# A change to a kernel

A Trainium2 kernel in Tile. Each change is traced through the code before it is run; then its result is given, and at the end why.

## The inputs

From the reference program:

~~~python
D_MODEL = 1024
BATCH = 1
SEQ = 2048
DEPTH = 1
HEAD_DIM = 64
N_MIXERS = 4
GROUP_WIDTH = D_MODEL // N_MIXERS
GROUP_HEADS = GROUP_WIDTH // HEAD_DIM
CHUNK = 128
POOL_WINDOWS = (2, 4, 8, 16)
POOL_GROUPS = len(POOL_WINDOWS)
POOL_GROUP_DIM = GROUP_WIDTH // POOL_GROUPS
WINDOW = 128
SWA_Q_HEADS = GROUP_HEADS
SWA_KV_HEADS = 2
SWA_GROUP = SWA_Q_HEADS // SWA_KV_HEADS
SB_HEADS = GROUP_HEADS
SB_BLOCK = 128
N_BUCKETS = 32
MAX_DISTANCE = 128
D_FF = ((8 * D_MODEL // 3 + 255) // 256) * 256
EPS = 1e-6
IN_SIZES = (GROUP_WIDTH, GROUP_WIDTH, GROUP_WIDTH,
            GROUP_WIDTH, SWA_KV_HEADS * HEAD_DIM, SWA_KV_HEADS * HEAD_DIM,
            GROUP_WIDTH, GROUP_WIDTH, GROUP_WIDTH)
D_IN = sum(IN_SIZES)
kernel_name = "hybrid_parallel_headgroup_trunk"
_first_inputs = setup_inputs
_narrow_inputs = setup_inputs
~~~

The reference program's inputs, by name, type and shape:

~~~text
x: float32 [1, 2048, 1024]
w_in: float32 [1, 1024, 2048]
w_out: float32 [1, 1024, 1024]
sgu_w: float32 [1, 4, 128, 128]
sgu_b: float32 [1, 4, 128]
pool_w: float32 [1, 4, 64, 64]
pool_scale: float32 [1, 256]
swa_sinks: float32 [1, 4]
rel_bias: float32 [32, 4]
mix_out_gain: float32 [1, 1024]
norm_mix: float32 [1, 1024]
norm_ffn: float32 [1, 1024]
w_gate_up: float32 [1, 1024, 5632]
w_down: float32 [1, 2816, 1024]
norm_final: float32 [1024]
~~~

## The kernel

This version passes the check below. Parts that the changes do not touch are left out, as marked.

~~~python
import math
from contextlib import ExitStack
import numpy as np
import concourse.bass as bass
import concourse.tile as tile
from concourse import mybir
F32 = mybir.dt.float32
F32R = mybir.dt.float32r
AF = mybir.ActivationFunctionType
ALU = mybir.AluOpType
PSUM = bass.MemoryType.PSUM
P = 128
T = 2048
D = 1024
# ... lines 15 to 17 left out
HD = 64
CH = 512
NCH = T // CH
NB = T // P
SUB = 256
NS = T // SUB
# ... lines 24 to 31 left out
def _constants():
    c = {}
    c["ident"] = np.eye(P, dtype=np.float32)
    c["ones"] = np.ones((P, P), np.float32)
    c["stack"] = np.concatenate([np.eye(HD, dtype=np.float32)] * 2, 0)
# ... lines 37 to 40 left out
    oh = np.zeros((32, 384), np.float32)
    oh[b[inside], j[inside]] = 1.0
    c["onehot"] = oh
# ... lines 44 to 47 left out
    for g in range(4):
        rows = slice((g % 2) * HD, (g % 2) * HD + HD)
# ... lines 50 to 54 left out
def _layout(inputs):
# ... lines 56 to 61 left out
    def cols(*ranges):
        return np.concatenate([w[:, :, lo:lo + n] for lo, n in ranges], 2)
    cm = [cols((o, P)) for o in (D_K, D_Q, B_IN, B_IN + P, D_K + P, D_Q + P, C_K, C_Q, C_Q + P)]
    a["w_cm"] = np.stack(cm, 0)
    a["w_v"] = cols((D_V, 256), (C_V, P))
    a["w_a"] = cols((A_U, 512))
# ... lines 68 to 84 left out
def build(nc, tc, A, upto=9):
    with ExitStack() as top:
        _build(nc, tc, A, top, upto)
def _build(nc, tc, A, top, upto):
    V, S, G = nc.vector, nc.scalar, nc.gpsimd
    def load(out, in_):
        nc.sync.dma_start(out, in_)
    const = top.enter_context(tc.tile_pool(name="const", bufs=1))
    dram = top.enter_context(tc.tile_pool(name="dram", bufs=1, space=bass.MemoryType.DRAM))
    yd = [dram.tile([CH, D], F32, name=f"yd{c}") for c in range(NCH)]
    vd = [dram.tile([CH, 256], F32, name=f"vd{c}") for c in range(NCH)]
    x2d = [dram.tile([CH, D], F32, name=f"x2d{c}") for c in range(NCH)]
    biasd = dram.tile([4, P, 384], F32, name="biasd")
    ident = const.tile([P, P], F32, name="ident")
    load(ident, A["c_ident"])
    ones = const.tile([P, P], F32, name="ones")
    load(ones, A["c_ones"])
    mhalf = const.tile([P, 16], F32, name="mhalf")
    G.memset(mhalf, -0.5)
    gmix = const.tile([P, KT], F32, name="gmix")
    load(gmix, A["norm_mix"])
    rx = const.tile([P, NB], F32, name="rx")
    def rstd(out, ss, n, pool):
        k = ss.shape[-1]
        t = pool.tile([P, k], F32, name="rs_t", tag=f"rs{k}", bufs=2)
        V.tensor_scalar(t, ss, 1.0 / n, EPS, op0=ALU.mult, op1=ALU.add)
# ... lines 111 to 118 stand in the diff
        for t in tfix:
            G.memset(t[:, CH:CH + 1], 1.0)
# ... lines 121 to 127 stand in the diff
                for i in range(2):
                    b = 2 * s + i
                    xt = pp.tile([P, D], F32, name="xt", tag="raw")
# ... lines 131 to 137 stand in the diff
                nc.tensor.matmul(bc[:, i * P:(i + 1) * P], ones, dg, start=True, stop=True)
            rbc = pp.tile([P, SUB], F32, name="rbc")
            S.copy(rbc, bc[:, :SUB])
            out = []
            for q in range(2):
                xr = pp.tile([P, 4, SUB], F32, name="xr", tag="raw")
                load(xr, A["xT"][q * CH:(q + 1) * CH, tok].rearrange("(k p) t -> p k t", p=P))
# ... lines 145 to 151 stand in the diff
            return out
        def split_w(pp, src, n, name):
            w = pp.tile([P, 2, KT, n], F32R, name=name, bufs=1)
            per = min(KT, D // n) if D % n == 0 else 2
            for k in range(0, KT, per):
                raw = pp.tile([P, per, n], F32, name="wraw", tag="raw")
                load(raw, src[:, k:k + per])
                S.copy(w[:, 0, k:k + per], raw)
                G.tensor_tensor(w[:, 1, k:k + per], raw, w[:, 0, k:k + per].bitcast(F32), op=ALU.subtract)
            return w
        def proj_cm(h, w):
            ps = psum.tile([P, CH], F32, name="ps", tag="mm")
            o = ps[:, :SUB]
            for k in range(KT):
                hk = h[k // 4][:, k % 4]
                nc.tensor.matmul(o, w[:, 0, k], hk[:, 0], start=k == 0, stop=False)
                nc.tensor.matmul(o, w[:, 0, k], hk[:, 1], start=False, stop=False)
                nc.tensor.matmul(o, w[:, 1, k], hk[:, 0], start=False, stop=k == KT - 1)
            return o
        def proj_tm(h, w, n, i):
            ps = psum.tile([P, CH], F32, name="ps", tag="mm")
            o = ps[:, :n]
            t = slice(i * P, (i + 1) * P)
            for k in range(KT):
                hk = h[k // 4][:, k % 4, :, t]
                nc.tensor.matmul(o, hk[:, 0], w[:, 0, k], start=k == 0, stop=False)
                nc.tensor.matmul(o, hk[:, 0], w[:, 1, k], start=False, stop=False)
                nc.tensor.matmul(o, hk[:, 1], w[:, 0, k], start=False, stop=k == KT - 1)
            return o
        def dup_q(ps, outs, cols):
            for h in range(2):
                q = outs[h]
                r = slice(h * HD, h * HD + HD)
                o = slice((1 - h) * HD, (1 - h) * HD + HD)
                S.copy(q[r, 0, cols], ps[r])
                V.tensor_tensor(q[r, 1, cols], ps[r], q[r, 0, cols].bitcast(F32), op=ALU.subtract)
                S.copy(q[o, 0, cols], ps[r])
                V.tensor_tensor(q[o, 1, cols], ps[r], q[r, 0, cols].bitcast(F32), op=ALU.subtract)
        def stack_k(ps, outs):
            for h in range(2):
                r = slice(h * HD, h * HD + HD)
                o = slice((1 - h) * HD, (1 - h) * HD + HD)
                S.copy(outs[h][r], ps[r])
                V.tensor_tensor(outs[h][o], ps[r], outs[h][r].bitcast(F32), op=ALU.subtract)
        def put_v(b, src):
            src = src.rearrange("p (h d) -> p h d", h=2)
            S.copy(vstack[:, b, :, 0:HD], src)
# ... lines 199 to 257 stand in the diff
        def store_y(s, lo, hi, tile_):
            half = slice((s % 2) * SUB, (s % 2 + 1) * SUB)
            load(yd[s // 2][half, lo:hi].rearrange("(b p) d -> p b d", p=P), tile_)
        def mixer_c(pp):
            sinks = pp.tile([P, 4], F32, name="sinks", bufs=1)
            load(sinks, A["swa_sinks"].broadcast_to([P, 4]))
            bias = pp.tile([P, 4, 256], F32, name="bias", bufs=1)
# ... lines 265 to 297 stand in the diff
                        zv = z.rearrange("p (h k) -> p h k", h=2)
                        for hd in range(2):
                            for u in range(2):
                                nc.tensor.matmul(zv[:, hd, lo:], q[hd][:, u, i * P:(i + 1) * P],
                                                 ck[g][:, i * P + lo:i * P + 256], start=u == 0, stop=u == 1)
                        V.scalar_tensor_tensor(lg[:, i, 2 * g:2 * g + 2, lo:], zv[:, :, lo:], 0.125,
# ... lines 304 to 309 stand in the diff
                V.tensor_tensor(nm, nm, sk, op=ALU.max)
                es = pp.tile([P, 2, 4], F32, name="es", tag="es")
                V.tensor_tensor(es, sk, nm, op=ALU.subtract)
                V.tensor_scalar(nm, nm, -1.0, None, op0=ALU.mult)
                S.activation(es, es, AF.Exp)
                su = pp.tile([P, 2, 4], F32, name="su", tag="su")
                for i in range(2):
                    for hd in range(4):
                        S.activation(lg[:, i, hd, :], lg[:, i, hd, :], AF.Exp, bias=nm[:, i, hd:hd + 1],
                                     accum_out=su[:, i, hd:hd + 1])
                V.tensor_tensor(su, su, es, op=ALU.add)
                V.reciprocal(su, su)
                yc = pp.tile([P, 2, 4, HD], F32, name="yc", tag="yc")
                for i in range(2):
# ... lines 324 to 330 stand in the diff
                            nc.tensor.transpose(tr[:, u * P:(u + 1) * P], lg[:, i, hd, u * P:(u + 1) * P], ident)
                        et = pp.tile([P, 256], F32, name="et", tag="et", bufs=3)
# ... lines 333 to 340 stand in the diff
                store_y(s, 512, 768, yc.rearrange("p b h d -> p b (h d)"))
            make_bias()
            return swa
        def mixer_a(pp):
            sgw = pp.tile([P, 4, P], F32, name="sgw", bufs=1)
            load(sgw, A["sgu_wT"])
            G.affine_select(out=sgw, in_=sgw, pattern=[[0, 4], [1, P]], compare_op=ALU.is_ge, fill=0.0, base=0,
                            channel_multiplier=-1)
            sgb = pp.tile([P, 4], F32, name="sgb", bufs=1)
            load(sgb, A["sgu_bT"])
            def gelu(ps, out):
                xs = pp.tile([P, 512], F32, name="xs", tag="ga")
                S.copy(xs, ps)
                q = pp.tile([P, 512], F32, name="gq", tag="gb")
                G.tensor_tensor(q, xs, xs, op=ALU.mult)
                V.tensor_scalar(q, q, 0.044715, 1.0, op0=ALU.mult, op1=ALU.add)
                G.tensor_tensor(q, q, xs, op=ALU.mult)
                S.activation(q, q, AF.Sigmoid, scale=GELU_C)
                G.tensor_tensor(out, q, xs, op=ALU.mult)
            def sgu(s, h, w):
                u = pp.tile([P, 2, 256], F32, name="u", tag="u")
# ... lines 362 to 367 stand in the diff
                    gv = g[:, 256:].rearrange("p (h d) -> p h d", h=4)
                    mu = pp.tile([P, 4], F32, name="mu", tag="mu")
                    V.tensor_reduce(mu, gv, axis=mybir.AxisListType.X, op=ALU.add)
                    V.tensor_scalar(mu, mu, -1.0 / HD, None, op0=ALU.mult)
                    mb = mu.rearrange("p (h o) -> p h o", o=1).broadcast_to([P, 4, HD])
                    V.tensor_tensor(gv, gv, mb, op=ALU.add)
                    sq = pp.tile([P, 256], F32, name="sq", tag="sq")
                    G.tensor_tensor(sq, g[:, 256:], g[:, 256:], op=ALU.mult)
                    vs = pp.tile([P, 4], F32, name="vs", tag="vs")
                    V.tensor_reduce(vs, sq.rearrange("p (h d) -> p h d", h=4), axis=mybir.AxisListType.X, op=ALU.add)
                    rv = pp.tile([P, 4], F32, name="rv", tag="rv")
                    rstd(rv, vs, HD, pp)
                    rb = rv.rearrange("p (h o) -> p h o", o=1).broadcast_to([P, 4, HD])
# ... lines 381 to 387 stand in the diff
                store_y(s, 0, 256, u)
            return sgu
        def mixer_b(pp):
            poolw = pp.tile([P, 2, P], F32, name="poolw", bufs=1)
            V.memset(poolw, 0.0)
            for g in range(4):
                r = slice((g % 2) * HD, (g % 2) * HD + HD)
                load(poolw[r, g // 2, r], A["pool_w"][g])
            pscale = pp.tile([P, 256], F32, name="pscale", bufs=1)
            load(pscale, A["pool_scale"].broadcast_to([P, 256]))
            pinv = pp.tile([P, 2], F32, name="pinv", bufs=1)
            load(pinv, A["c_inv"])
            phead = pp.tile([P, 2, 16], F32, name="phead", bufs=1)
            load(phead, A["c_head"])
            hist = [pp.tile([P, 16], F32, name=f"hist{t}", bufs=1) for t in range(2)]
            for t in range(2):
                V.memset(hist[t], 0.0)
            def pool(s, h, ws):
                yb = pp.tile([P, 2, 256], F32, name="yb", tag="yb")
# ... lines 407 to 412 stand in the diff
                    if s < NS - 1:
                        V.tensor_copy(hist[t], xs[:, SUB:])
                    cur = xs
                    sums = []
                    for step in ([1, 2] if t == 0 else [1, 2, 4, 8]):
                        nx = pp.tile([P, W], F32, name="pnx", tag="pb", bufs=3)
                        lo = 2 * step - 1
                        V.tensor_tensor(nx[:, lo:], cur[:, lo:], cur[:, lo - step:W - step], op=ALU.add)
                        sums.append(nx)
                        cur = nx
                    pl = pp.tile([P, SUB], F32, name="pl", tag="pc", bufs=1)
                    for half, sm in ((0, sums[-2]), (1, sums[-1])):
                        r = slice(half * HD, half * HD + HD)
                        V.scalar_tensor_tensor(pl[r], sm[r, 16:], pinv[r, t:t + 1], xs[r, 16:],
                                               op0=ALU.mult, op1=ALU.subtract)
# ... lines 428 to 434 stand in the diff
                    sc = pscale[:, t * P:(t + 1) * P].rearrange("p (o d) -> p o d", o=1).broadcast_to([P, 2, P])
                    V.tensor_tensor(yb[:, :, t * P:(t + 1) * P], o[:, :SUB].rearrange("p (i d) -> p i d", i=2), sc,
# ... lines 437 to 515 stand in the diff
                load(y, yd[b // 4][(b % 4) * P:(b % 4 + 1) * P, :])
                xr = op.tile([P, D], F32, name="xres", tag="xres")
                load(xr, A["x"][rows, :])
                ss = op.tile([P, 4], F32, name="oss", tag="oss")
                for m in range(4):
                    junk = op.tile([P, 256], F32, name="ojunk", tag="ojunk", bufs=1)
                    S.activation(junk, y[:, m * 256:(m + 1) * 256], AF.Square, accum_out=ss[:, m:m + 1])
                r = op.tile([P, 4], F32, name="orr", tag="orr")
                rstd(r, ss, 256, op)
                for m in range(4):
                    V.tensor_scalar(y[:, m * 256:(m + 1) * 256], y[:, m * 256:(m + 1) * 256], r[:, m:m + 1], None,
                                    op0=ALU.mult)
                yT = op.tile([P, KT, 2, P], F32R, name="yT", tag="yT")
                for half in range(2):
                    tr = psum.tile([P, CH], F32, name="ytr", tag="tr")
                    for k in range(4):
                        kk = half * 4 + k
                        nc.tensor.transpose(tr[:, k * P:(k + 1) * P], y[:, kk * P:(kk + 1) * P], ident)
                    trv = tr.rearrange("p (k t) -> p k t", k=4)
                    ks = slice(half * 4, half * 4 + 4)
                    S.copy(yT[:, ks, 0, :], trv)
                    V.tensor_tensor(yT[:, ks, 1, :], trv, yT[:, ks, 0, :].bitcast(F32), op=ALU.subtract)
                for half in range(2):
                    cs = slice(half * CH, (half + 1) * CH)
                    ps = psum.tile([P, CH], F32, name="ops", tag="mm")
                    for k in range(KT):
                        nc.tensor.matmul(ps, yT[:, k, 0, :], wo[k][:, 0, cs], start=k == 0, stop=False)
# ... lines 543 to 549 stand in the diff
        gffn = fp.tile([P, D], F32, name="gffn", bufs=1)
        load(gffn, A["norm_ffn"].broadcast_to([P, D]))
        gfin = fp.tile([P, D], F32, name="gfin", bufs=1)
        load(gfin, A["norm_final"].broadcast_to([P, D]))
        TB = 1024
        NT = TB // P
        def fsplit(src, n=D):
            raw = fp.tile([P, n], F32, name="fraw", tag="fraw", bufs=3)
            load(raw, src)
            w = fp.tile([P, 2, n], F32R, name="fw", tag="fw", bufs=6)
            S.copy(w[:, 0], raw)
            G.tensor_tensor(w[:, 1], raw, w[:, 0].bitcast(F32), op=ALU.subtract)
            return w
        def rnorm(xa, g, out, junk):
            ss = fp.tile([P, 1], F32, name="fss", tag="fss")
            S.activation(junk, xa, AF.Square, accum_out=ss)
            r = fp.tile([P, 1], F32, name="fr", tag="fr")
            rstd(r, ss, D, fp)
            V.scalar_tensor_tensor(out, xa, r, g, op0=ALU.mult, op1=ALU.mult)
        for blk in range(T // TB):
            xa = []
            hT = fp.tile([P, KT, 2, TB], F32R, name="hT", tag="hT", bufs=1)
            for i in range(NT):
                b = blk * NT + i
                x = fp.tile([P, D], F32, name="xa", tag="xa", bufs=NT)
                load(x, x2d[b // 4][(b % 4) * P:(b % 4 + 1) * P, :])
                xa.append(x)
                h2 = fp.tile([P, D], F32, name="h2", tag="h2", bufs=1)
                rnorm(x, gffn, h2, h2)
                for half in range(2):
                    tr = psum.tile([P, CH], F32, name="htr", tag="dn")
                    for k in range(4):
                        kk = half * 4 + k
                        nc.tensor.transpose(tr[:, k * P:(k + 1) * P], h2[:, kk * P:(kk + 1) * P], ident)
                    trv = tr.rearrange("p (k t) -> p k t", k=4)
                    ks = slice(half * 4, half * 4 + 4)
                    t = slice(i * P, (i + 1) * P)
                    S.copy(hT[:, ks, 0, t], trv)
                    V.tensor_tensor(hT[:, ks, 1, t], trv, hT[:, ks, 0, t].bitcast(F32), op=ALU.subtract)
            acts = []
            for f in range(NF):
                pss = []
                for u in range(2):
                    w = fsplit(A["w_gu"][f, :, u].rearrange("p k m -> p (k m)"))
                    pair = [psum.tile([P, CH], F32, name="gu", tag=f"gu{u}") for _ in range(2)]
                    for k in range(KT):
                        sl = slice(k * P, (k + 1) * P)
# ... lines 597 to 600 left out
                    pss.append(pair)
                a = fp.tile([P, 2, TB], F32R, name="act", tag="act", bufs=3)
                for n in range(2):
                    cs = slice(n * CH, (n + 1) * CH)
                    sg = fp.tile([P, CH], F32, name="sg", tag="sg")
                    S.activation(sg, pss[0][n], AF.Sigmoid)
                    V.tensor_tensor(sg, pss[0][n], sg, op=ALU.mult)
                    V.tensor_tensor(sg, pss[1][n], sg, op=ALU.mult)
                    S.copy(a[:, 0, cs], sg)
                    V.tensor_tensor(a[:, 1, cs], sg, a[:, 0, cs].bitcast(F32), op=ALU.subtract)
                acts.append((a, fsplit(A["w_down"][f * P:(f + 1) * P, :])))
                if len(acts) == 2 or f == NF - 1:
                    for i in range(NT):
                        t = slice(i * P, (i + 1) * P)
                        for n in range(2):
                            cs = slice(n * CH, (n + 1) * CH)
                            ps = psum.tile([P, CH], F32, name="dn", tag="dn")
                            m = [(a[:, ai, t], w[:, wi, cs]) for a, w in acts for ai, wi in ((0, 0), (0, 1), (1, 0))]
                            for q, (l, rr) in enumerate(m):
                                nc.tensor.matmul(ps, l, rr, start=q == 0, stop=q == len(m) - 1)
                            V.tensor_tensor(xa[i][:, cs], ps, xa[i][:, cs], op=ALU.add)
                    acts = []
            for i in range(NT):
                o = fp.tile([P, D], F32, name="fo", tag="h2", bufs=1)
                rnorm(xa[i], gfin, o, o)
                load(A["out"][blk * TB + i * P:blk * TB + (i + 1) * P, :], o)
def kernel(**inputs):
    import concourse.bacc as bacc
    from concourse.bass_utils import run_bass_kernel_spmd
    arrays = _layout(inputs)
    nc = bacc.Bacc("TRN2", target_bir_lowering=False, num_devices=1)
    A = {n: nc.dram_tensor("in_" + n, v.shape, mybir.dt.from_np(v.dtype), kind="ExternalInput").ap()
         for n, v in arrays.items()}
    A["out"] = nc.dram_tensor("out_0", (T, D), F32, kind="ExternalOutput").ap()
    with tile.TileContext(nc) as tc:
        build(nc, tc, A)
    r = run_bass_kernel_spmd(nc, [{"in_" + n: v for n, v in arrays.items()}], core_ids=[0])
    return r.results[0]["out_0"].reshape(1, T, D)
~~~

## The check

Each version is built for the chip and then run in the instruction-level simulator with its race detector on. The run must end, and the outputs must be finite and agree with the reference within bounds. A version can fail by a data race, a semaphore race, a deadlock, NaN or inf, wrong values, a read of memory that it has not written, or a refusal by the build. The simulator fills memory that was never written with NaN and refuses most reads of bytes that still belong to an earlier tile. Tile gives a tile its slot at its first write; tiles of one tag take their slots in the order in which the code first writes them, while other ready work may be reordered; a deadlock over slots is found when the kernel is built.

## Change 1, to the kernel above

~~~diff
--- before.py
+++ after.py
@@ -111,8 +111,9 @@
         G.tensor_tensor(out, t, mhalf[:, :k], op=ALU.pow)
     with ExitStack() as ph1:
         psum = ph1.enter_context(tc.tile_pool(name="psum1", bufs=2, space=PSUM))
-        c1 = ph1.enter_context(tc.tile_pool(name="c1", bufs=1, side="left"))
-        sb = ph1.enter_context(tc.tile_pool(name="sb", bufs=2, side="left"))
+        ph1sb = ExitStack()
+        c1 = ph1sb.enter_context(tc.tile_pool(name="c1", bufs=1, side="left"))
+        sb = ph1sb.enter_context(tc.tile_pool(name="sb", bufs=2, side="left"))
         stack = c1.tile([P, HD], F32, name="stack")
         load(stack, A["c_stack"])
         tfix = [c1.tile([P, CH + 1], F32, name=f"tfix{i}") for i in range(3)]
@@ -121,7 +122,7 @@
         tcount = [0]
         kstack = [c1.tile([P, T], F32R, name=f"kstack{h}") for h in range(2)]
         vstack = c1.tile([P, NB, 2, P], F32R, name="vstack")
-        def make_h(s, pp, first):
+        def make_h(s, pp, first, hb=4):
             tok = slice(s * SUB, (s + 1) * SUB)
             if first:
                 ss = pp.tile([P, 2], F32, name="ss")
@@ -131,7 +132,7 @@
                     load(xt, A["x"][b * P:(b + 1) * P, :])
                     S.activation(xt, xt, AF.Square, accum_out=ss[:, i:i + 1])
                 rstd(rx[:, 2 * s:2 * s + 2], ss, D, pp)
-            bc = psum.tile([P, CH], F32, name="bc", tag="mm")
+            bc = psum.tile([P, CH], F32, name="bc", tag="ms", bufs=1)
             for i in range(2):
                 dg = pp.tile([P, P], F32, name="dg")
                 V.tensor_scalar(dg, ident, rx[:, 2 * s + i:2 * s + i + 1], None, op0=ALU.mult)
@@ -145,7 +146,7 @@
                 for k in range(4):
                     V.scalar_tensor_tensor(xr[:, k], xr[:, k], gmix[:, 4 * q + k:4 * q + k + 1], rbc,
                                            op0=ALU.mult, op1=ALU.mult)
-                h = pp.tile([P, 4, 2, SUB], F32R, name="h", tag="h", bufs=4)
+                h = pp.tile([P, 4, 2, SUB], F32R, name="h", tag="h", bufs=hb)
                 S.copy(h[:, :, 0], xr)
                 G.tensor_tensor(h[:, :, 1], xr, h[:, :, 0].bitcast(F32), op=ALU.subtract)
                 out.append(h)
@@ -199,59 +200,71 @@
             V.tensor_tensor(vstack[:, b, :, HD:P], src, vstack[:, b, :, 0:HD].bitcast(F32), op=ALU.subtract)
         def stick(c, pair, q):
             ysb = sb.tile([P, 4, 2, HD], F32, name="ysb", tag="ysb", bufs=1)
-            for h in range(2):
-                acc = psum.tile([P, CH], F32, name="acc", tag="acc")
-                carry = [1.0] * 4
-                first = True
-                for j in range(c, -1, -1):
-                    wq = []
-                    for i in range(4):
-                        n = P * (i + 1) if j == c else CH
-                        c0 = CH - n
-                        z = psum.tile([P, CH], F32, name="z", tag="z")
-                        qs = slice(i * P, (i + 1) * P)
-                        ks = kstack[h][:, j * CH:j * CH + n]
-                        nc.tensor.matmul(z[:, :n], q[h][:, 0, qs], ks, start=True, stop=False)
-                        nc.tensor.matmul(z[:, :n], q[h][:, 1, qs], ks, start=False, stop=True)
-                        t = tfix[tcount[0] % 3]
-                        tcount[0] += 1
-                        S.activation(t[:, c0:CH], z[:, :n], AF.Sigmoid, scale=-0.125)
-                        s = sb.tile([P, CH], F32, name="s", tag="s", bufs=6)
-                        S.activation(s[:, c0:CH], z[:, :n], AF.Sigmoid, scale=0.125)
-                        if j == c:
-                            for tl, fill in ((t, 1.0), (s, 0.0)):
-                                G.affine_select(out=tl[:, CH - P:CH], in_=tl[:, CH - P:CH], pattern=[[-1, P]],
-                                                compare_op=ALU.is_gt, fill=fill, base=0, channel_multiplier=1)
-                        pr = sb.tile([P, CH + 1], F32, name="pr", tag="pr", bufs=3)
-                        V.tensor_tensor_scan(pr[:, c0:][:, ::-1], t[:, c0:][:, ::-1], t[:, c0:][:, ::-1],
-                                             carry[i], op0=ALU.mult, op1=ALU.bypass)
-                        if j > 0:
-                            carry[i] = sb.tile([P, 1], F32, name="cr", tag="cr", bufs=12)
-                            G.tensor_copy(carry[i], pr[:, c0:c0 + 1])
-                        V.tensor_tensor(s[:, c0:], s[:, c0:], pr[:, c0 + 1:], op=ALU.mult)
-                        wq.append(s)
-                    for kb in range(4):
-                        lo = kb if j == c else 0
-                        tr = psum.tile([P, CH], F32, name="tr", tag="tr")
-                        for i in range(lo, 4):
-                            col = (3 - i + kb) * P if j == c else kb * P
-                            nc.tensor.transpose(tr[:, i * P:(i + 1) * P], wq[i][:, col:col + P], ident)
-                        wt = sb.tile([P, 2, CH], F32R, name="wt", tag="wt", bufs=2)
-                        r = slice(lo * P, CH)
-                        S.copy(wt[:, 0, r], tr[:, r])
-                        V.tensor_tensor(wt[:, 1, r], tr[:, r], wt[:, 0, r].bitcast(F32), op=ALU.subtract)
-                        vs = vstack[:, 4 * j + kb, h, :]
-                        nc.tensor.matmul(acc[:, r], vs, wt[:, 0, r], start=first, stop=False)
-                        last = j == 0 and kb == 3
-                        nc.tensor.matmul(acc[:, r], vs, wt[:, 1, r], start=False, stop=last)
-                        first = False
+            acc = [None, None]
+            carry = [[1.0] * 4 for _ in range(2)]
+            def weights(h, j, i, out):
+                n = P * (i + 1) if j == c else CH
+                c0 = CH - n
+                z = psum.tile([P, CH], F32, name="z", tag="z")
+                qs = slice(i * P, (i + 1) * P)
+                ks = kstack[h][:, j * CH:j * CH + n]
+                nc.tensor.matmul(z[:, :n], q[h][:, 0, qs], ks, start=True, stop=False)
+                nc.tensor.matmul(z[:, :n], q[h][:, 1, qs], ks, start=False, stop=True)
+                t = tfix[tcount[0] % 3]
+                tcount[0] += 1
+                S.activation(t[:, c0:CH], z[:, :n], AF.Sigmoid, scale=-0.125)
+                w = sb.tile([P, CH], F32, name="s", tag="s", bufs=8)
+                S.activation(w[:, c0:], z[:, :n], AF.Sigmoid, scale=0.125)
+                if j == c:
+                    for tl, fill in ((t, 1.0), (w, 0.0)):
+                        G.affine_select(out=tl[:, CH - P:CH], in_=tl[:, CH - P:CH], pattern=[[-1, P]],
+                                        compare_op=ALU.is_gt, fill=fill, base=0, channel_multiplier=1)
+                pr = sb.tile([P, CH + 1], F32, name="pr", tag="pr", bufs=3)
+                V.tensor_tensor_scan(pr[:, c0:][:, ::-1], t[:, c0:][:, ::-1], t[:, c0:][:, ::-1],
+                                     carry[h][i], op0=ALU.mult, op1=ALU.bypass)
+                if j > 0:
+                    carry[h][i] = sb.tile([P, 1], F32, name="cr", tag="cr", bufs=12)
+                    G.tensor_copy(carry[h][i], pr[:, c0:c0 + 1])
+                V.tensor_tensor(w[:, c0:], w[:, c0:], pr[:, c0 + 1:], op=ALU.mult)
+                out.append(w)
+            def values(h, j, kb, wq):
+                lo = kb if j == c else 0
+                r = slice(lo * P, CH)
+                tr = psum.tile([P, CH], F32, name="tr", tag="tr")
+                for i in range(lo, 4):
+                    col = (3 - i + kb) * P if j == c else kb * P
+                    nc.tensor.transpose(tr[:, i * P:(i + 1) * P], wq[i][:, col:col + P], ident)
+                wt = sb.tile([P, 2, CH], F32R, name="wt", tag="wt", bufs=2)
+                S.copy(wt[:, 0, r], tr[:, r])
+                V.tensor_tensor(wt[:, 1, r], tr[:, r], wt[:, 0, r].bitcast(F32), op=ALU.subtract)
+                vs = vstack[:, 4 * j + kb, h, :]
+                first = j == c and kb == 0
+                if first:
+                    acc[h] = psum.tile([P, CH], F32, name="acc", tag="acc", bufs=1)
+                nc.tensor.matmul(acc[h][:, r], vs, wt[:, 0, r], start=first, stop=False)
+                nc.tensor.matmul(acc[h][:, r], vs, wt[:, 1, r], start=False, stop=j == 0 and kb == 3)
+            def finish(h):
                 accs = sb.tile([P, CH], F32, name="accs", tag="accs", bufs=1)
-                S.copy(accs, acc)
-                yp = psum.tile([P, CH], F32, name="yp", tag="acc")
+                S.copy(accs, acc[h])
+                yp = psum.tile([P, CH], F32, name="yp", tag="ms", bufs=1)
                 for i in range(4):
                     nc.tensor.matmul(yp[:, i * HD:(i + 1) * HD], accs[:, i * P:(i + 1) * P], stack,
                                      start=True, stop=True)
                 S.copy(ysb[:, :, h, :], yp[:, :4 * HD].rearrange("p (i d) -> p i d", d=HD))
+            groups = [(h, j) for h in range(2) for j in range(c, -1, -1)]
+            prev = None
+            for g in groups + [None]:
+                wq = []
+                for i in range(4):
+                    if g:
+                        weights(*g, i, wq)
+                        yield 0.45
+                    if prev:
+                        values(*prev[0], i, prev[1])
+                        yield 0.9
+                if prev and prev[0][1] == 0:
+                    finish(prev[0][0])
+                prev = (g, wq)
             col = 768 + pair * P
             load(yd[c][:, col:col + P].rearrange("(b p) d -> p b d", p=P),
                  ysb.rearrange("p b h d -> p b (h d)"))
@@ -265,33 +278,39 @@
             def make_bias():
                 rb = pp.tile([32, 4], F32, name="rb", tag="rb", bufs=1)
                 load(rb, A["rel_bias"])
-                oh = pp.tile([32, 384], F32, name="oh", tag="oh", bufs=1)
+                work = pp.tile([P, 4, 512], F32, name="bwork", tag="lg")
+                oh = work[:32, 0, :384]
                 load(oh, A["c_onehot"])
-                om = pp.tile([P, 384], F32, name="om", tag="om", bufs=1)
+                om = work[:, 1, :384]
                 load(om, A["c_outside"].broadcast_to([P, 384]))
                 for h in range(4):
-                    lh = pp.tile([32, P], F32, name="lh", tag="lh", bufs=1)
+                    lh = work[:32, 2, :P]
                     V.tensor_copy(lh, rb[:, h:h + 1].broadcast_to([32, P]))
-                    bp = psum.tile([P, CH], F32, name="bp", tag="mm")
+                    bp = psum.tile([P, CH], F32, name="bp", tag="ms", bufs=1)
                     nc.tensor.matmul(bp[:, :384], lh, oh, start=True, stop=True)
-                    bs = pp.tile([P, 384], F32, name="bs", tag="bs", bufs=1)
+                    bs = work[:, 3, :384]
                     V.tensor_tensor(bs, bp[:, :384], om, op=ALU.add)
                     load(biasd[h], bs)
                     flat = biasd[h].rearrange("p j -> (p j)")
                     load(bias[:, h, :], flat[127:127 + P * 383].rearrange("(p j) -> p j", j=383)[:, :256])
             ck = [pp.tile([P, P + SUB], F32R, name=f"ck{g}", bufs=1) for g in range(2)]
-            cv = pp.tile([P, NB, P], F32, name="cv", bufs=1)
-            for c in range(NCH):
-                load(cv[:, 4 * c:4 * c + 4, :], vd[c][:, P:].rearrange("(b p) d -> p b d", p=P))
-            def swa(s, h, w_k, w_q):
+            def swa(s, pp, w_k, w_q):
+                h = make_h(s, pp, False, 2)
+                yield 0.5
                 if s > 0:
                     for g in range(2):
                         V.tensor_copy(ck[g][:, 0:P], ck[g][:, SUB:].bitcast(F32))
                 stack_k(proj_cm(h, w_k), [ck[g][:, P:] for g in range(2)])
+                yield 2.6
+                cv = pp.tile([P, 3, P], F32, name="cv", tag="cv")
+                if s > 0:
+                    load(cv[:, 0, :], vd[(s - 1) // 2][(1 - s % 2) * SUB + P:(1 - s % 2) * SUB + 2 * P, P:])
+                load(cv[:, 1:3, :], vd[s // 2][(s % 2) * SUB:(s % 2 + 1) * SUB, P:].rearrange("(b p) d -> p b d", p=P))
                 lg = pp.tile([P, 2, 4, 256], F32, name="lg", tag="lg")
                 for g in range(2):
                     q = [pp.tile([P, 2, SUB], F32R, name="cq", tag="cq", bufs=4) for _ in range(2)]
                     dup_q(proj_cm(h, w_q[g]), q, slice(0, SUB))
+                    yield 2.6
                     for i in range(2):
                         lo = P if s == 0 and i == 0 else 0
                         z = psum.tile([P, CH], F32, name="zc", tag="z")
@@ -304,6 +323,7 @@
                                                bias[:, 2 * g:2 * g + 2, lo:], op0=ALU.mult, op1=ALU.add)
                         if lo:
                             V.memset(lg[:, i, 2 * g:2 * g + 2, :lo], NEG)
+                        yield 0.5
                 nm = pp.tile([P, 2, 4], F32, name="nm", tag="nm")
                 V.tensor_reduce(nm, lg, axis=mybir.AxisListType.X, op=ALU.max)
                 sk = sinks.rearrange("p (o h) -> p o h", o=1).broadcast_to([P, 2, 4])
@@ -324,7 +344,7 @@
                     b = 2 * s + i
                     blocks = [1] if b == 0 else [0, 1]
                     r = slice(blocks[0] * P, 256)
-                    o = psum.tile([P, CH], F32, name="o", tag="mm")
+                    o = psum.tile([P, CH], F32, name="o", tag="ms", bufs=1)
                     for hd in range(4):
                         tr = psum.tile([P, CH], F32, name="trc", tag="tr")
                         for u in blocks:
@@ -333,8 +353,9 @@
                         S.copy(et[:, r], tr[:, r])
                         for u in blocks:
                             nc.tensor.matmul(o[:, hd * HD:(hd + 1) * HD], et[:, u * P:(u + 1) * P],
-                                             cv[:, b - 1 + u, (hd // 2) * HD:(hd // 2 + 1) * HD],
+                                             cv[:, i + u, (hd // 2) * HD:(hd // 2 + 1) * HD],
                                              start=u == blocks[0], stop=u == 1)
+                        yield 0.45
                     ob = o[:, :256].rearrange("p (h d) -> p h d", h=4)
                     sb_ = su[:, i, :].rearrange("p (h o) -> p h o", o=1).broadcast_to([P, 4, HD])
                     V.tensor_tensor(yc[:, i], ob, sb_, op=ALU.mult)
@@ -362,6 +383,7 @@
                 v = pp.tile([P, 2, 256], F32, name="v", tag="v")
                 for i in range(2):
                     ps = proj_tm(h, w, 512, i)
+                    yield 5.2
                     g = pp.tile([P, 512], F32, name="g", tag="gc")
                     gelu(ps, g)
                     V.tensor_copy(u[:, i, :], g[:, 0:256])
@@ -381,7 +403,7 @@
                     V.tensor_tensor(v[:, i, :].rearrange("p (h d) -> p h d", h=4), gv, rb, op=ALU.mult)
                 for hd in range(4):
                     r = slice(hd * HD, (hd + 1) * HD)
-                    m = psum.tile([P, CH], F32, name="m", tag="mm")
+                    m = psum.tile([P, CH], F32, name="m", tag="ms", bufs=1)
                     mv = m[:, :P].rearrange("p (i d) -> p i d", i=2)
                     nc.tensor.matmul(mv, sgw[:, hd, :], v[:, :, r], start=True, stop=True)
                     V.scalar_tensor_tensor(u[:, :, r], mv, sgb[:, hd:hd + 1], u[:, :, r], op0=ALU.add, op1=ALU.mult)
@@ -407,6 +429,7 @@
                 W = SUB + 16
                 for t in range(2):
                     ps = proj_cm(h, ws[t])
+                    yield 2.6
                     xs = pp.tile([P, W], F32, name="pxs", tag="pa")
                     V.tensor_copy(xs[:, 0:16], hist[t])
                     S.copy(xs[:, 16:], ps)
@@ -428,7 +451,7 @@
                         if s == 0:
                             V.tensor_tensor(pl[r, :16], sm[r, 16:32], phead[r, t, :], op=ALU.mult)
                             V.tensor_tensor(pl[r, :16], pl[r, :16], xs[r, 16:32], op=ALU.subtract)
-                    o = psum.tile([P, CH], F32, name="po", tag="mm")
+                    o = psum.tile([P, CH], F32, name="po", tag="ms", bufs=1)
                     for i in range(2):
                         nc.tensor.matmul(o[:, i * P:(i + 1) * P], pl[:, i * P:(i + 1) * P], poolw[:, t, :],
                                          start=True, stop=True)
@@ -437,79 +460,20 @@
                                     op=ALU.mult)
                 store_y(s, 256, 512, yb)
             return pool
-        def new_q():
-            return [sb.tile([P, 2, CH], F32R, name="dq", tag="dq", bufs=4) for _ in range(2)]
-        def phase(name):
-            return tc.tile_pool(name=name, bufs=2, side="right", reuse_waits="tile")
-        with phase("ph0") as pp:
-            w_k = split_w(pp, A["w_cm"][0], P, "w_k")
-            w_q = split_w(pp, A["w_cm"][1], P, "w_q")
-            w_v = split_w(pp, A["w_v"], 384, "w_v")
-            w_b = [split_w(pp, A["w_cm"][2 + t], P, f"w_b{t}") for t in range(2)]
-            pool = mixer_b(pp)
-            for c in range(NCH):
-                q = new_q()
-                for s in (2 * c, 2 * c + 1):
-                    h = make_h(s, pp, True)
-                    tok = slice(s * SUB, (s + 1) * SUB)
-                    half = slice((s % 2) * SUB, (s % 2 + 1) * SUB)
-                    stack_k(proj_cm(h, w_k), [k[:, tok] for k in kstack])
-                    dup_q(proj_cm(h, w_q), q, half)
-                    vt = pp.tile([P, 2, 256], F32, name="vt")
-                    for i in range(2):
-                        ps = proj_tm(h, w_v, 384, i)
-                        put_v(2 * s + i, ps[:, 0:P])
-                        S.copy(vt[:, i, :], ps[:, P:])
-                    load(vd[c][half, :].rearrange("(b p) d -> p b d", p=P), vt)
-                    pool(s, h, w_b)
-                stick(c, 0, q)
-        with phase("ph1") as pp:
-            w_a = split_w(pp, A["w_a"], 512, "w_a")
-            w_k = split_w(pp, A["w_cm"][4], P, "w_k")
-            w_q = split_w(pp, A["w_cm"][5], P, "w_q")
-            sgu = mixer_a(pp)
-            for c in range(NCH):
-                q = new_q()
-                vt = pp.tile([P, 4, P], F32, name="vt", tag="vt")
-                load(vt, vd[c][:, 0:P].rearrange("(b p) d -> p b d", p=P))
-                for i in range(4):
-                    put_v(4 * c + i, vt[:, i, :])
-                for s in (2 * c, 2 * c + 1):
-                    h = make_h(s, pp, False)
-                    tok = slice(s * SUB, (s + 1) * SUB)
-                    half = slice((s % 2) * SUB, (s % 2 + 1) * SUB)
-                    if c == 0:
-                        sgu(s, h, w_a)
-                    stack_k(proj_cm(h, w_k), [k[:, tok] for k in kstack])
-                    dup_q(proj_cm(h, w_q), q, half)
-                    if c > 0:
-                        sgu(s, h, w_a)
-                stick(c, 1, q)
-        with phase("ph2") as pp:
-            w_k = split_w(pp, A["w_cm"][6], P, "w_k")
-            w_q = [split_w(pp, A["w_cm"][7 + g], P, f"w_q{g}") for g in range(2)]
-            swa = mixer_c(pp)
-            for s in range(NS):
-                swa(s, make_h(s, pp, False), w_k, w_q)
-        if upto == 1:
-            with tc.tile_pool(name="dbg", bufs=2, side="right") as dp:
-                for b in range(NB):
-                    t = dp.tile([P, D], F32, name="t")
-                    load(t, yd[b // 4][(b % 4) * P:(b % 4 + 1) * P, :])
-                    load(A["out"][b * P:(b + 1) * P, :], t)
-            return
-        with tc.tile_pool(name="op", bufs=2, side="right", reuse_waits="tile") as op:
+        emitted = [0]
+        def out_proj(op):
             gout = op.tile([P, KT], F32, name="gout", bufs=1)
             load(gout, A["mix_out_gain"])
             wo = []
             for k in range(KT):
-                raw = op.tile([P, D], F32, name="oraw", tag="oraw")
+                raw = op.tile([P, D], F32, name="oraw", tag="oraw", bufs=1)
                 load(raw, A["w_out"][k * P:(k + 1) * P, :])
                 w = op.tile([P, 2, D], F32R, name="wo", tag=f"wo{k}", bufs=1)
                 S.activation(w[:, 0], raw, AF.Copy, scale=gout[:, k:k + 1])
                 V.scalar_tensor_tensor(w[:, 1], raw, gout[:, k:k + 1], w[:, 0].bitcast(F32),
                                        op0=ALU.mult, op1=ALU.subtract)
                 wo.append(w)
+            yield 0.0
             for b in range(NB):
                 rows = slice(b * P, (b + 1) * P)
                 y = op.tile([P, D], F32, name="y", tag="y")
@@ -543,7 +507,121 @@
                         nc.tensor.matmul(ps, yT[:, k, 0, :], wo[k][:, 1, cs], start=False, stop=False)
                         nc.tensor.matmul(ps, yT[:, k, 1, :], wo[k][:, 0, cs], start=False, stop=k == KT - 1)
                     V.tensor_tensor(xr[:, cs], ps, xr[:, cs], op=ALU.add)
+                    yield 5.5
                 load(x2d[b // 4][(b % 4) * P:(b % 4 + 1) * P, :], xr)
+                emitted[0] = b + 1
+        def new_q():
+            return [sb.tile([P, 2, CH], F32R, name="dq", tag="dq", bufs=4) for _ in range(2)]
+        def phase(name):
+            return tc.tile_pool(name=name, bufs=2, side="right", reuse_waits="tile")
+        def drain(gen):
+            for _ in gen:
+                pass
+        def merge(main, fill, ratio):
+            due = 0.0
+            for cost in main:
+                due += cost * ratio
+                while due > 0:
+                    got = next(fill, None)
+                    if got is None:
+                        due = -1e9
+                    else:
+                        due -= got
+        def tokens(s):
+            return slice(s * SUB, (s + 1) * SUB), slice((s % 2) * SUB, (s % 2 + 1) * SUB)
+        q = {}
+        with phase("ph0") as pp:
+            w_k = split_w(pp, A["w_cm"][0], P, "w_k")
+            w_q = split_w(pp, A["w_cm"][1], P, "w_q")
+            w_v = split_w(pp, A["w_v"], 384, "w_v")
+            w_b = [split_w(pp, A["w_cm"][2 + t], P, f"w_b{t}") for t in range(2)]
+            pool = mixer_b(pp)
+            def feed0(c):
+                q[c] = new_q()
+                for s in (2 * c, 2 * c + 1):
+                    h = make_h(s, pp, True)
+                    yield 0.5
+                    tok, half = tokens(s)
+                    stack_k(proj_cm(h, w_k), [k[:, tok] for k in kstack])
+                    yield 2.6
+                    dup_q(proj_cm(h, w_q), q[c], half)
+                    yield 2.6
+                    vt = pp.tile([P, 2, 256], F32, name="vt")
+                    for i in range(2):
+                        ps = proj_tm(h, w_v, 384, i)
+                        put_v(2 * s + i, ps[:, 0:P])
+                        S.copy(vt[:, i, :], ps[:, P:])
+                        yield 3.9
+                    load(vd[c][half, :].rearrange("(b p) d -> p b d", p=P), vt)
+                    yield from pool(s, h, w_b)
+            drain(feed0(0))
+            for c in range(NCH - 1):
+                f = feed0(c + 1)
+                merge(stick(c, 0, q[c]), f, 38.0 / (10.8 * (c + 1)))
+                drain(f)
+        with phase("ph1") as pp:
+            w_a = split_w(pp, A["w_a"], 512, "w_a")
+            w_k = split_w(pp, A["w_cm"][4], P, "w_k")
+            w_q = split_w(pp, A["w_cm"][5], P, "w_q")
+            sgu = mixer_a(pp)
+            hs = {}
+            def gate1(c):
+                for s in (2 * c, 2 * c + 1):
+                    hs[s] = make_h(s, pp, False)
+                    yield 0.5
+                    yield from sgu(s, hs[s], w_a)
+            def feed1(c):
+                q[c] = new_q()
+                vt = pp.tile([P, 4, P], F32, name="vt", tag="vt", bufs=1)
+                load(vt, vd[c][:, 0:P].rearrange("(b p) d -> p b d", p=P))
+                for i in range(4):
+                    put_v(4 * c + i, vt[:, i, :])
+                for s in (2 * c, 2 * c + 1):
+                    tok, half = tokens(s)
+                    if c > 0:
+                        hs[s] = make_h(s, pp, False)
+                        yield 0.5
+                    stack_k(proj_cm(hs[s], w_k), [k[:, tok] for k in kstack])
+                    yield 2.6
+                    dup_q(proj_cm(hs[s], w_q), q[c], half)
+                    yield 2.6
+                    if c > 0:
+                        yield from sgu(s, hs[s], w_a)
+            f = gate1(0)
+            merge(stick(NCH - 1, 0, q[NCH - 1]), f, 0.5)
+            drain(f)
+            drain(feed1(0))
+            for c in range(NCH - 1):
+                f = feed1(c + 1)
+                merge(stick(c, 1, q[c]), f, 34.0 / (10.8 * (c + 1)))
+                drain(f)
+        with phase("ph2") as pp:
+            w_k = split_w(pp, A["w_cm"][6], P, "w_k")
+            w_q = [split_w(pp, A["w_cm"][7 + g], P, f"w_q{g}") for g in range(2)]
+            swa = mixer_c(pp)
+            done = [0]
+            def feed2():
+                for s in range(NS):
+                    yield from swa(s, pp, w_k, w_q)
+                    done[0] = s + 1
+            f = feed2()
+            merge(stick(NCH - 1, 1, q[NCH - 1]), f, 1.5)
+            ph1sb.close()
+            with tc.tile_pool(name="op", bufs=2, side="left", reuse_waits="tile") as op:
+                o = out_proj(op)
+                next(o)
+                for cost in f:
+                    due = cost * 2.0
+                    while due > 0 and emitted[0] < 4 * (done[0] // 2):
+                        due -= next(o)
+                drain(o)
+        if upto == 1:
+            with tc.tile_pool(name="dbg", bufs=2, side="right") as dp:
+                for b in range(NB):
+                    t = dp.tile([P, D], F32, name="t")
+                    load(t, yd[b // 4][(b % 4) * P:(b % 4 + 1) * P, :])
+                    load(A["out"][b * P:(b + 1) * P, :], t)
+            return
     with ExitStack() as ph3:
         psum = ph3.enter_context(tc.tile_pool(name="psum3", bufs=2, space=PSUM, reuse_waits="tile"))
         fp = ph3.enter_context(tc.tile_pool(name="fp", bufs=2, side="left", reuse_waits="tile"))
~~~

### Trace

1. Hunks in order.
 - c1 and sb move to their own stack, `ph1sb`, on the left side.
 - `make_h` gains `hb`; `bc` moves to PSUM tag `ms`, bufs=1.
 - `stick` becomes a generator: `s` bufs 6→8, `acc` bufs=1, `yp` in `ms`.
 - `make_bias` places its scratch in one `lg` tile; `bp` goes to `ms`.
 - `cv` becomes a three-block tile per step; `swa` yields, and `o` goes to `ms`.
 - `sgu` and `pool` yield; `m` and `po` go to `ms`.
 - `out_proj` is a generator, `oraw` bufs=1, with counter `emitted`.
 - The drivers `merge`, `feed0`, `gate1`, `feed1` and `feed2` interleave the generators; `op` opens on the left inside ph2.

2. PSUM banks: `mm` 2, `z` 2, `tr` 2, `acc` 1, `ms` 1 make 8, and the memory has 8. `ytr` and `ops` reuse `tr` and `mm`. The count fits.

3. SBUF in bytes per partition, rounded to 32.
 - const: 512+512+64+32+64 = 1184.
 - c1: 256+3·2080+16384+16384 = 39264.
 - sb: 2048+16384+6240+384+8192+2048+16384 = 51680.
 - The left side holds 92128.
 - ph1: weights 49152, raw 8192, h 32768, rbc 2048, dg 1024, sgw 2048, sgb 32, ga/gb/gc 12288, u/v 8192, sq 2048, small ones 256, vt 2048, making 120096.
 - Together 212224, against 224−16 KiB = 212992 by the Trainium skill's SBUF page, which gives that size only as approximate. It fits by about 600.
 - ph0: weights 57344, raw 8192, h 32768, rbc/dg 3072, poolw/pscale 2048, phead 128, pa 2176, pb 3264, pl 1024, yb 4096, vt 4096, and 288 for hist, pinv, ss and rs2, making 118496. The total is 210624.
 - ph2 needs about 94.5 KB, and op 103648. With const that is about 199300.

4. `stick` for c=0: groups (0,0), (1,0), None. In the first pass only weights run. In the second, weights(1,0,i) alternate with values(0,0,i,wq). Then `finish(0)` runs, and the third pass gives values(1,..) and `finish(1)`. Live `s` tiles peak at 4 current + 4 previous = 8, equal to bufs. For a diagonal block i=2, n=384 and c0=128; columns (3-2+kb)·128 for kb≤2 start at 128, so every read column is written. `acc[1]` is first written after `S.copy(accs, acc[h])` of h=0. No carry goes stale: each `carry[h][i]` is read at the next j, with 8 of 12 slots live at most.

5. Can `ms` deadlock? In `swa`, `o` is first written, then `yield 0.45` lets `finish` ask for `yp` in the same single slot. The rest of `o`'s work needs `tr`, `et`, `lg`, `cv`, `su` and a `yc` slot. The interposed stick work on `tr` needs `wt` and `acc`, and `acc` is freed by the `accs` copy, which precedes `yp`. Nothing that `o` still needs depends on `yp`, so `yp` merely waits. The `bc`, `m`, `po` and `bp` uses have no yield between write and last read.

6. Keys and values under interleaving: stick(c,..) reads chunks ≤c, while feed0/feed1(c+1) write chunk c+1. stick(3,0) merges only with gate1(0), which touches neither kstack nor vstack; feed1(0) follows. `dq` holds two chunks in 4 slots. `hs[0]` and `hs[1]` hold 4 `h` slots until feed1(0). These places are ordered by code order and tile tracking.

7. `cv`: for s=4, block 7 is wanted in slot 0; vd[(3)//2]=vd[1], rows 256+128=384:512, correct. For s=5, block 9: vd[2] rows 128:256, correct. `cv[:, i + u]` for s=0, i=0 starts at u=1, so unwritten slot 0 is not read. `make_bias`: oh, om, lh and bs are rows 0 to 3 of `work`, each written before its read.

8. After `ph1sb.close()`, swa uses `pp`, `ident` and `ones` only, so no closed tile is touched.

9. The last merge decides how far out_proj may go. Each `next(o)` returns after one half of a block. `emitted[0] = b + 1` runs only when the generator is resumed after the second half, and that same resume continues into block b+1: `load(y, yd[b // 4][(b % 4) * P:(b % 4 + 1) * P, :])`. So does `while due > 0 and emitted[0] < 4 * (done[0] // 2)` keep the generator out of the next chunk? With emitted=11 and block 11 finished, 11<12 admits one more call, which sets 12 and starts block 12.

10. Is that call reached too early? swa has 1+1+2·(1+2)+8 = 16 yields, costing 13.9. stick(3,1) yields 32·0.45+32·0.9 = 43.2, times 1.5 = 64.8. That is four steps (55.6) plus about 9.2 of s=4, roughly its first 6 yields. Then each yield of f gives due at most 5.2, so exactly one `next(o)` at 5.5.
 - Limit 8 applies while done is 4 or 5. The 17th call starts block 8, when about 10 yields of s=4 and 6 of s=5 have passed. yd[2] rows 0:256 were already stored by s=4, so block 8 escapes. emitted=8 then stops it.
 - When f resumes into s=6, done=6 and the limit is 12. Calls on the yields of s=6: 8 second half, 9, 9, 10, 10, 11, 11, and the eighth starts block 12.

11. At the eighth yield of s=6 (the last logits of g=1), `store_y(s, 512, 768, ...)` for s=6 is still eight yields away. Block 12 loads yd[3] rows 0:128, all 1024 columns. Columns 0:256, 256:512 and 768:1024 come from earlier phases; 512:768 are written only by swa(6). The load precedes that store in code, so tile tracking orders the store after the read; it cannot make the read see it. Those DRAM bytes have had no writer. A few yields' shift in the merge does not matter, since the wait at emitted=8 resynchronises at done=6.

12. Consequence: y columns 512:768 are fill. Square with accum, the m=2 scale, the transposes and all of x2d rows for block 12 would carry it on.

13. Ranking: the SBUF sum is close but fits, and the `ms` slot has no cycle. The certain fault is the off-by-one gate in step 9, a read of yd[3] before any write of its mixer-C columns. It should be met as an unwritten read; if the simulator let it through, NaN would follow.

Verdict before the run: it reads memory that it has not written, or goes out of bounds (chance of passing: 6 in 100).

### Result

The version produced NaN or inf.

~~~text
NonfiniteError: yd3_63 has 32768 nan elements, 25%
~~~

## Trying a fix

Steps 9 to 11 found it. The message's 32768 elements are 128 rows by 256 columns, 25% of a 128 by 1024 load of `yd3`: columns 512:768 of block 12. `emitted` must advance, with the `x2d` store, before the block's last yield.

~~~diff
--- before.py
+++ after.py
@@ -508,7 +508,8 @@
                         nc.tensor.matmul(ps, yT[:, k, 1, :], wo[k][:, 0, cs], start=False, stop=k == KT - 1)
                     V.tensor_tensor(xr[:, cs], ps, xr[:, cs], op=ALU.add)
+                    if half == 1:
+                        load(x2d[b // 4][(b % 4) * P:(b % 4 + 1) * P, :], xr)
+                        emitted[0] = b + 1
                     yield 5.5
-                load(x2d[b // 4][(b % 4) * P:(b % 4 + 1) * P, :], xr)
-                emitted[0] = b + 1
         def new_q():
             return [sb.tile([P, 2, CH], F32R, name="dq", tag="dq", bufs=4) for _ in range(2)]
~~~

The count now reaches 8 or 12 while the generator rests at the end of block 7 or 11, so the gate admits no call into the next chunk. Blocks 12 to 15 come from `drain(o)`, after `swa` has stored step 7. The initial `yield 0.0` still precedes block 0. No tile, tag or buffer count changes. What remains is slot order, or a race in the tail that the NaN hid. Chance of passing: 90 in 100.

The patched version passed the check.

The pass confirms that the count now stops at the chunk limit, and it clears the tail of the race or slot fault that the forecast left open; the patched version was not run on a chip. The patch cures the fault and gives up only the early starts of blocks 8 and 12. "with the `x2d` store" asks for more than needed: nothing in ph2 reads `x2d`, so advancing `emitted` was enough. `done` also advances only on the resume after `swa`'s last yield, but `store_y` stands in that same resume, so `done` is current whenever `f` rests.

## Why change 1 failed

A generator runs the statements after a `yield` only on its next resume, so where that same resume goes on into the next block, a counter that gates it has to be current when it rests, or the gate has to allow for its lag. Before the change the mixer C loop ended before `op` opened.

A chip would be harmed too: the program reads those bytes before their only writer, and no dependency tracking can make a load see a later store. This follows from the code; not run on a chip.

The trace in hindsight. The verdict was right about the cause; the message shows NaN at the load itself, not a separate refusal of an unwritten read. Steps 9 to 11 decided it, and their counts hold.

Step 8 is false: "swa uses `pp`, `ident` and `ones` only". Through `make_h` it also reads `rx` and `gmix`; both lie in `const`, so its conclusion stands. Step 11 is false in a detail: columns 896:1024 of `yd[3]` do not come from an earlier phase but from `stick(NCH - 1, 1, ...)`, which the merge inside ph2 runs to its end before `op` opens, so they are written in time and its conclusion stands.

The first run got as far as the load of `yd[3]`, so the build found room for the 212224 bytes of step 3 and no slot deadlock of the kind weighed in step 5; the patched version then ran to its end. Step 3 takes `KT` as 8, a value whose definition is not printed but which the `4 * q + k` and `half * 4 + k` indexing supports.

To carry over. When Python generators interleave a producer and a consumer, check whether the progress counter in the gate is updated before the consumer's yield or only on the resume that already starts the next block. Then count calls up to each limit, and compare the load's place in code with the store it needs.
